# A change to a kernel

A Trainium2 kernel in raw Bass. Each change is traced through the code before it is run; then its result is given, and at the end why.

## The inputs

From the reference program:

~~~python
D_MODEL = 2048
BATCH = 1
SEQ = 256
DEPTH = 1
HEAD_DIM = 128
NSA_HEADS = 8
NSA_KV_HEADS = 2
CMP_LEN = 32
CMP_STRIDE = 16
CMP_HIDDEN = 2 * HEAD_DIM
SEL_BLOCK = 64
SEL_TOP_N = 16
NSA_WINDOW = 512
NSA_Q_CHUNK = 64
SWA_HEADS = 8
SWA_KV_HEADS = 2
SWA_WINDOW = 128
MOBA_HEADS = 8
MOBA_KV_HEADS = 2
MOBA_BLOCK = 256
MOBA_TOP_K = 3
MOBA_Q_CHUNK = 16
BAND_BLOCK = 128
N_BUCKETS = 32
BUCKET_MAX_DIST = 128
TOTAL_HEADS = NSA_HEADS + SWA_HEADS + MOBA_HEADS
N_BRANCHES = 3
MIX_WIDTH = NSA_HEADS * HEAD_DIM
D_FF = 4 * D_MODEL
RMS_EPS = 1e-6
NEG_INF = -1e30
FORCE_SCORE = 1e30
TINY = 1e-30
SPLIT_POINTS = tuple(int(v) for v in np.cumsum(SPLIT_SIZES)[:-1])
D_IN = sum(SPLIT_SIZES)
DEPTH_2 = 2
CHUNK = 64
Q_BLOCK = 128
NORM_EPS = 1e-6
A_HEADS = 8
A_HEAD_DIM = 128
IDX_HEADS = 16
IDX_DIM = 64
TOPK_MAX = 256
POOL_WINDOWS = (2, 4, 8, 16)
POOL_GROUP = 256
POOL_WIDTH = POOL_GROUP * len(POOL_WINDOWS)
C_HEADS = 8
Q_LORA = 512
KV_LORA = 256
QK_NOPE = 128
QK_ROPE = 64
def setup_inputs(seed=0):
    out = dict(first_inputs(seed))
    for name, value in second_inputs(seed + 1).items():
        if name != "x":
            out[name + "_2"] = value
    return out
def setup_inputs(seed=0):
    import zlib
    import numpy as np
    out = dict(_drawn_inputs(seed))
    spreads = {}
    factors = {'swa_sinks': 4.01,
     'norm_mix': 3.519,
     'q_norm_g_2': 8.0,
     'kv_norm_g_2': 4.335,
     'lru_ba_2': 200.0,
     'lru_bx_2': 153.408,
     'lru_conv_b_2': 64.0,
     'lru_wa_2': 35.768,
     'lru_lambda_2': 26.432,
     'lru_conv_w_2': 8.0,
     'lru_wx_2': 8.0}
    for name, (base, spread) in spreads.items():
        noise = np.random.default_rng([zlib.crc32(name.encode()), seed]).standard_normal(out[name].shape)
        drawn = base * np.exp(spread * noise) if base else spread * noise
        out[name] = jnp.asarray(drawn.astype(out[name].dtype))
    for name, factor in factors.items():
        out[name] = (out[name] * factor).astype(out[name].dtype)
    return out
~~~

## The kernel

This version passes the check below. Parts that the changes do not touch are left out, as marked.

~~~python
from contextlib import ExitStack
import numpy as np
import concourse.bass as bass
from concourse import mybir
F32 = mybir.dt.float32
F32R = mybir.dt.float32r
I32 = mybir.dt.int32
ALU = mybir.AluOpType
ACT = mybir.ActivationFunctionType
AX = mybir.AxisListType.X
P = 128
TOK = 256
D = 2048
# ... lines 14 to 19 left out
SPLIT = 4
# ... lines 21 to 23 left out
BW = 512
NCH = 8
BIAS_ROWS = 32
BIAS_IN = 16 * 2 * (P // BIAS_ROWS)
HEADS, KV = 8, 2
HD = 128
# ... lines 30 to 85 left out
def build_program(nc, d):
    with ExitStack() as ctx:
        def sb(name, shape, dt=F32):
            return ctx.enter_context(nc.sbuf_tensor(name, shape, dt))
        def sem(name):
            return ctx.enter_context(nc.semaphore(name))
        xres = sb("xres", [P, 2, D])
# ... lines 93 to 97 left out
        lh = (l_both[:, :, 0:TOK], l_both[:, :, TOK:2 * TOK])
# ... lines 99 to 104 left out
        ident = sb("ident_sb", [P, P])
# ... lines 106 to 112 left out
        main = sb("main", [P, 11136])
        ps = ctx.enter_context(nc.psum_tensor("ps", [P, 8, 512], F32))
        scr = nc.dram_tensor("bias_rows", [24, BIAS_ROWS, 384], F32, kind="Internal").ap()
        def view(tensor, off, *dims):
            n = int(np.prod(dims))
            v = tensor[:, off:off + n]
            if len(dims) == 2:
                v = v.rearrange("p (a b) -> p a b", a=dims[0])
            if len(dims) == 3:
                v = v.rearrange("p (a b c) -> p a b c", a=dims[0], b=dims[1])
            return v
        raw_in = [sem(f"raw_in{i}") for i in range(RING)]
        hi_done, lo_done, chunk_used = sem("hi_done"), sem("lo_done"), sem("chunk_used")
        acc_free = sem("acc_free")
        rows_ready = sem("rows_ready")
        tp_done, thi_done, lhs_ready = sem("tp_done"), sem("thi_done"), sem("lhs_ready")
        cleared = sem("cleared")
        thi_half, lhs_half = sem("thi_half"), sem("lhs_half")
# ... lines 131 to 136 stand in the diff
        cmp_sum = sem("cmp_sum")
        merged = sem("merged")
        dve_seq, squares_done, pool_seq = sem("dve_seq"), sem("squares_done"), sem("pool_seq")
        stat_v, stat_a = sem("stat_v"), sem("stat_a")
        tt_done, half_out, x_rows, xt_pe, xt_hi, xt_lo, norm_v = [sem(n) for n in (
            "tt_done", "half_out", "x_rows", "xt_pe", "xt_hi", "xt_lo", "norm_v")]
        post_v, post_a, next_v, next_a = [sem(n) for n in ("post_v", "post_a", "next_v", "next_a")]
        at_t, at_qk, at_s, at_l, at_mx, at_e, at_r, at_p = [sem("at_" + n) for n in ("t", "qk", "s", "l", "mx", "e", "r", "p")]
        at_pt, at_ptc, at_pv, at_pvg, at_ohi, at_o = [sem("at_" + n) for n in ("pt", "ptc", "pv", "pvg", "ohi", "o")]
        out_st = sem("out_st")
        pool_pe, pool_dve, pool_act, lru_pe, conv_ready = [sem(n) for n in ("pool_pe", "pool_dve", "pool_act", "lru_pe", "conv_ready")]
        sp_v, sp_a = sem("sp_v"), sem("sp_a")
        ix_rows, ix_t, ix_q, ix_s, ix_r, ix_d = [sem("ix_" + n) for n in ("rows", "t", "q", "s", "r", "d")]
        conv_a, conv_m, hid_hi, hid_ready = [sem(n) for n in ("conv_a", "conv_m", "hid_hi", "hid_ready")]
        aux_in, lru_v, lru_a, rope_v, rope_a = [sem(n) for n in ("aux_in", "lru_v", "lru_a", "rope_v", "rope_a")]
        mlp_a, mlp_hi, mlp_lo = sem("mlp_a"), sem("mlp_hi"), sem("mlp_lo")
        rb_v, rb_pe, rb_a, z_a, z_v, conv_z, conv_d = [sem(n) for n in ("rb_v", "rb_pe", "rb_a", "z_a", "z_v", "conv_z", "conv_d")]
        row0_pe, row0_free = [sem(n) for n in ("row0_pe", "row0_free")]
# ... lines 155 to 166 left out
        tp4 = ps[:, 4:6, :].rearrange("p a (b c) -> p (a b) c", b=2)
# ... lines 168 to 195 left out
        gwide = late[:, 0:D]
# ... lines 197 to 217 left out
        def load_block(sp, q, w, row0, col, width=BW, nch=NCH, k0=0, kt=2):
            for c in range(nch):
                rows = w[row0 + P * kt * c:row0 + P * kt * (c + 1), :]
# ... lines 221 to 224 left out
        def split_hi(act, q, ks):
            for k in ks:
# ... lines 227 to 232 left out
                nc.scalar.activation(w_hi[:, k % RING, 0:n], raw[:, k % RING, 0:n], ACT.Copy).then_inc(hi_done, 1)
# ... lines 234 to 258 left out
        def mm_half(pe, q, k, lhs, kts, out, tt, first, last, w=BW):
# ... lines 260 to 331 left out
        def turn(pe, t, rows, ready, n=4, tp=None):
# ... lines 333 to 366 left out
        def gains(name, layer=0):
            a = PACK[name] + 16 * layer
            return pk[:, a:a + 16]
# ... lines 370 to 398 left out
        def bank(T, kind, n):
# ... lines 400 to 402 left out
        def pe_attend(pe, us, n0, e0, g0, T, between=None):
# ... lines 404 to 450 left out
        def act_attend(act, us, n0, e0, g0, T, between=None):
            ends = [j for j, u in enumerate(us) if u.last]
            for i in range(len(us) + out_lag(T)):
# ... lines 454 to 476 left out
                if 0 <= j < len(us) and us[j].last:
                    u, g = us[j], g0 + ends.index(j)
                    act.wait_ge(at_pv, n0 + j + 1)
                    nc.scalar.activation(u.out[0], ps[:, bank(T, "bo", g), 0:TOK], ACT.Copy).then_inc(at_ohi, 1)
        def dve_attend(dve, us, n0, g0, T, chain, between=None, ahead=None):
            ends = [j for j, u in enumerate(us) if u.last]
            for i in range(len(us) + out_lag(T)):
# ... lines 484 to 519 left out
                if 0 <= j < len(us):
# ... lines 521 to 525 left out
                    nc.vector.tensor_copy(T["pt"][n % 2][0:kk, 0:w], ps[0:kk, bank(T, "bp", n), 0:w]).then_inc(at_ptc, 1)
# ... lines 527 to 544 left out
        parts_d = [view(main, a, 2, BW) for a in (3072, 8272, 9296)]
        PAD = 16
        pu, pa, pb = [view(late, 1088 * j, 4, PAD + TOK) for j in range(3)]
        pu1, pb1 = [view(m_rows[:, j], 0, 4, PAD + TOK) for j in range(2)]
        pool_out = ps[:, 6:8, :].rearrange("p a (b c) -> p (a b) c", b=2)
        inv_head = view(late, 3264, 4, PAD)
        score = late[:, 2944:3328]
        relu_h = [late[:, 3328 + 384 * j:3712 + 384 * j] for j in range(2)]
        sel_mask, lim = main[:, 4176:4560], main[:, 4560:4944]
        ki2, kiT = view(main, 10400, 2, P), main[:, 10656:10912]
        wi_s, top1, top0 = main[:, 10912:10944], main[:, 10944:10952], main[:, 10952:10960]
        macc = view(main, 0, 2, D)
        hid2 = view(main, 4096, 2, BW)
        z4 = view(main, 4096, 4, TOK)
        tp_first = ps[:, 2:4, :].rearrange("p a (b c) -> p (a b) c", b=2)
# ... lines 560 to 565 stand in the diff
        junk = [late[:, 2944 + BW * j:2944 + BW * (j + 1)] for j in range(2)]
        zc = view(main, 0, 2, CD_X)
        zx, zy = view(main, 1664, 2, 1024), view(main, 0, 2, BW)
        rr, ii = view(main, 1664, 8, TOK), view(main, 3712, 8, TOK)
        xin, xc = view(main, 5760, 8, 3 + TOK), view(main, 7832, 8, TOK)
        mul = view(main, 5760, 8, TOK)
        decay_a, gy = view(late, 0, 8, TOK), (view(late, 2048, 4, TOK), view(main, 3712, 4, TOK))
        zq, zkv = m_rows[:, :, 0:1536], l_rows[:, :, 1536:3584]
        parts_m = [macc[:, :, BW * b:BW * (b + 1)] for b in (1, 2, 3)]
        qrow, kr2, krT = m_rows[:, :, 3584:4096].rearrange("p t (h c) -> p t h c", h=8), view(cst, 0, 2, P), main[:, 10112:10368]
        krT = (krT, cst[:, 2 * P:4 * P])
        qrT = view(late, 3072, 4, TOK)
# ... lines 578 to 593 left out
        O2, O4, O6 = 2, 4, 6
        Q_AB, Q_ABO, Q_F0, Q_CD, Q_CDO, Q_F1 = 68, 79, 83, 107, 114, 118
        U_AB, U_ABO, U_F0, U_CD, U_CDO, U_F1 = 72, 83, 90, 114, 127, 134
# ... lines 597 to 600 left out
        ud = [Unit([zab[:, tt, HD * h:HD * (h + 1)] for tt in range(2)], [zab[:, tt, 1024 + HD * h:1024 + HD * (h + 1)] for tt in range(2)],
# ... lines 602 to 604 left out
        um = [Unit([zq[:, tt, 192 * h:192 * h + HD] for tt in range(2)], [zkv[:, tt, 256 * h:256 * h + HD] for tt in range(2)],
                   [zkv[:, tt, 256 * h + HD:256 * h + 2 * HD] for tt in range(2)], cmask2, (mh[0][:, h, :], mh[1][:, h, :]),
                   TD["qk"][h % 2][:, 0:TOK], TD["qk"][h % 2][:, TOK:2 * TOK], scale=SM_MLA,
                   rope=(qrT[:, h // 2, :], krT[h % 2]))
              for h in range(HEADS)]
        HALVES = [t + b for t in (0, T_O, T_X1) for b in range(4)] + [T_CD]
# ... lines 611 to 616 stand in the diff
        AB_BLOCKS += [(BW * j, BW) for j in range(6)]
        AB_POOL = 5
        CD_BLOCKS = ((0, 512), (512, 320), (832, 512), (1344, 512), (1856, 512), (2368, 512))
        CD_W, CD_QU, CD_Y1, CD_KU, CD_END = [O2 + n for n in (40, 42, 48, 56, 60)]
# ... lines 621 to 624 left out
        for b, plan in ((2, BOTH), (3, BOTH), (4, LAST)):
            s0 = sum(n is None for n, _ in A_ORDER)
# ... lines 627 to 636 left out
        AMID_A, AMID_B, AMID_C = (4, 1, 32), (36, 1, 48), (4, 2, 28)
        OUT_ORDER = [(b, 1) for b in (1, 2, 3)] + [(0, 1), (0, 0)] + [(b, 0) for b in (1, 2, 3)]
        OUT_PARTS, OUT_ENDS = 12, (20, 24, 28, 32)
        AMID_OUT = (0, 1, OUT_PARTS)
        R_M, R_AB, R_CD = 6, 11, 14
# ... lines 642 to 647 left out
        def _(sp):
# ... lines 649 to 655 left out
            sp.dma_start(ident[:], d["ident"]).then_inc(ident_in, 16)
            sp.dma_start(xres[:, :, 0:2 * P], x_cols(0, 2 * P)).then_inc(x_half, 16)
            sp.dma_start(pk[:, a:n], d["pack"][:, a:n]).then_inc(head_in, 16)
            sp.dma_start(raw[:, 0, 0:w], wi[0:P, c:c + w]).then_inc(w_first, 16)
            sp.dma_start(raw[:, 0, w:2 * w], wi[P:2 * P, c:c + w]).then_inc(raw_in[0], 16)
            sp.dma_start(xres[:, :, 2 * P:BW], x_cols(2 * P, BW)).then_inc(x_in[0], 16)
            sp.dma_start(raw[:, 1, 0:w], wi[2 * P:3 * P, c:c + w]).then_inc(w_second, 16)
            sp.dma_start(raw[:, 1, w:2 * w], wi[3 * P:4 * P, c:c + w]).then_inc(raw_in[1], 16)
            sp.dma_start(xres[:, :, BW:BW + 2 * P], x_cols(BW, BW + 2 * P)).then_inc(x_third, 16)
            load_block(sp, 0, wi, 4 * P, c, width=w, nch=1, k0=2)
            sp.dma_start(xres[:, :, BW + 2 * P:2 * BW], x_cols(BW + 2 * P, 2 * BW)).then_inc(x_in[1], 16)
# ... lines 667 to 672 left out
            for k in range(NCH, len(A_ORDER)):
                b, c = A_ORDER[k]
                if b is None:
                    rows = d["cmp_w1"][c // NCH][4 * P * (c % NCH):4 * P * (c % NCH + 1), :]
# ... lines 677 to 736 left out
            for tt in range(2):
                for h in range(2):
                    sp.wait_ge(x_rows, 24 + 4 * tt + 2 * h + 2)
                    sp.dma_start(d["out"][P * tt:P * (tt + 1), 2 * BW * h:2 * BW * (h + 1)],
                                 xres[:, tt, 2 * BW * h:2 * BW * (h + 1)]).then_inc(out_st, 16)
            sp.wait_ge(out_st, 64)
        @block.gpsimd
        def _(pool):
# ... lines 745 to 754 left out
            pool.dma_start(sinkb, d["swa_sinks"].to_broadcast([P, HEADS])).then_inc(small_in, 16)
# ... lines 756 to 759 left out
            pool.dma_start(scr, r_rows.unsqueeze(1).to_broadcast([24, BIAS_ROWS, 384])).then_inc(scr_st, 16)
# ... lines 761 to 776 left out
            pool.sem_inc(merged, 1)
            with pool.Fori(0, 2) as i:
                for e in range(2):
                    pool.wait_ge(acc_free, U_M + 8 + 2 * e + 2 + 4 * i)
                    o = main[:, bass.ds(2 * BW * e + 4 * BW * i, 2 * BW)].rearrange("p (t c) -> p t c", t=2)
                    nc.gpsimd.tensor_tensor(o, o, ybuf, ALU.add).then_inc(merged, 1)
            for n in range(4):
                pool.wait_ge(acc_free, U_M + 16 + 2 * n + 2)
                o = mix[n]
                nc.gpsimd.tensor_tensor(o, o, ybuf, ALU.add).then_inc(merged, 1)
            pool.wait_ge(chunk_used, 8 * Q_O)
            pool.dma_start(gwide, d["norm_final"].to_broadcast([P, D])).then_inc(gain_in, 16)
            pool.wait_ge(gain_in, 16)
            for b in range(4):
                pool.wait_ge(squares_done, 16 + 4 * b + 2)
# ... lines 792 to 800 stand in the diff
                    nc.gpsimd.tensor_tensor(o, o, g, ALU.mult).then_inc(merged, 1)
            def load_mixer_end(layer):
                pool.wait_ge(at_o, G_L if layer == 0 else G_ALL)
                pool.wait_ge(at_pv, N_L if layer == 0 else N_ALL)
                pool.dma_start(gpost_mix, d["mix_post"][layer:layer + 1, :].to_broadcast([P, D])).then_inc(gain_in, 16)
                pool.dma_start(fcw.rearrange("p a b -> p (a b)"), d["ffn_conv_w"][layer]).then_inc(gain_in, 16)
                pool.dma_start(fcb, d["ffn_conv_b"][layer]).then_inc(gain_in, 16)
            def load_ffn_gains(layer):
                pool.wait_ge(acc_free, (U_F0, U_F1)[layer])
                pool.dma_start(gpost_ffn, d["ffn_post"][layer:layer + 1, :].to_broadcast([P, D])).then_inc(gain_in, 16)
            pool.wait_ge(merged, 13)
# ... lines 812 to 814 left out
            pool.dma_start(inv_head.rearrange("p a b -> p (a b)"), d["inv_head"].to_broadcast([P, 64])).then_inc(aux_in, 16)
            pool.wait_ge(pool_dve, 2)
# ... lines 817 to 856 stand in the diff
            first_products(0, (0,), lh[1], w_hi)
# ... lines 858 to 865 stand in the diff
            turn_part(4, (x_third, 16)).then_inc(tp_half, 1)
            pe.wait_ge(thi_done, 1)
            pe.wait_ge(hi_first, 2)
            first_products(1, (0,), lh[0], w_hi)
            pe.wait_ge(lhs_ready, 1)
# ... lines 871 to 873 left out
            turn_part(6, (x_in[1], 16)).then_inc(tp_done, 1)
# ... lines 875 to 877 left out
            pe.wait_ge(lo_done, 2)
            first_products(1, (1,), lh[0], w_lo).then_inc(chunk_used, 1)
# ... lines 880 to 886 stand in the diff
            for c in range(3, NCH):
                if c % 2 == 0:
                    pe.wait_ge(lhs_half, c // 2 + 1)
                else:
                    pe.wait_ge(lhs_ready, c // 2 + 1)
# ... lines 892 to 909 left out
            def cmp_chunk(n, k):
                s, c = n // NCH, n % NCH
                if n == 0:
                    pe.wait_ge(lhs_ready, T_CMP + 1)
# ... lines 914 to 965 left out
            def merge_chunks(c0, c1):
                for c in range(c0, c1):
                    n, k = c // 12, c % 12
                    j = k if k < 8 else k - 8
                    rows, kts = lh if k < 8 else mh, (2 * j, 2 * j + 1)
# ... lines 971 to 1008 left out
            def mlp_group(q, u, r, first=False, last=False):
                for b in range(4):
                    hook = None
                    if first and b == 0:
                        def hook(c):
                            if c == 1:
                                turn(pe, T_O + 3, xres[:, :, 3 * BW:4 * BW], (acc_free, U_O + 4))
                    turned_block(pe, q + b, u + b, range(4) if b % 2 == 0 else range(4, 8), hook=hook,
                                 need=(lhs_ready, T_O) if first and b == 0 else None)
                for b in range(4):
                    hook = None
                    if last and b > 0:
                        def hook(b=b):
                            turn(pe, T_X1 + b - 1, xres[:, :, BW * (b - 1):BW * b], (merged, 9 + b))
# ... lines 1023 to 1029 stand in the diff
                pe.wait_ge(pool_dve, 1 + b)
                pe.wait_ge(raw_in[b], 16 * (Q_AB + AB_POOL + 1))
                pw = raw[:, b, :].rearrange("p (k c) -> p k c", k=4)
                for j in range(4):
                    o = (pool_out, tp4)[b][:, j, :]
# ... lines 1035 to 1041 left out
            def index_step(p):
                if p == 0:
                    pe.wait_ge(ix_rows, 1)
                    pe.wait_ge(pool_dve, 6)
                    pe.wait_ge(lhs_ready, T_PU + 2)
# ... lines 1047 to 1098 left out
            def mixer_out(q, o, u, r, us, n, e, g):
                pe_attend(pe, us, n, e, g, TD, lambda i: out_chunks(q, o, u, r, amid(AMID_OUT, i - 1), amid(AMID_OUT, i)))
                pe.wait_ge(at_qk, e + HEADS)
                out_chunks(q, o, u, r, OUT_PARTS, OUT_ENDS[0] - 4)
                pe.wait_ge(at_l, n + HEADS)
                pe.wait_ge(at_ptc, n + HEADS)
                pe.wait_ge(at_o, g + HEADS)
                out_chunks(q, o, u, r, OUT_ENDS[0] - 4, OUT_ENDS[2])
                pe.wait_ge(acc_free, u + 5)
# ... lines 1108 to 1143 left out
            def ffn(s, q, o, u, t, h, layer):
# ... lines 1145 to 1152 left out
                for g in range(2):
# ... lines 1154 to 1156 left out
                    if g == 0:
                        first_block(s, q, o, acc(0))
                        turned_block(pe, q + 1, u + 1, range(4, 8), k0=o, hook=first_turn)
                        pe.wait_ge(lhs_ready, t + 1)
# ... lines 1161 to 1219 left out
            pe.wait_ge(lhs_ready, T_CD + 2)
# ... lines 1221 to 1235 left out
            pe.wait_ge(lhs_ready, T_CD + 7)
# ... lines 1237 to 1242 left out
        def _(act):
# ... lines 1244 to 1255 left out
            def squares_m(b):
                for tt in range(2):
                    square(macc[:, tt, BW * b:BW * (b + 1)], ssp[:, tt, b:b + 1])
# ... lines 1259 to 1261 left out
            def scaled(b, u, used, dst, scale, par, w=BW, func=ACT.Copy, row0=None):
                act.wait_ge(*((chunk_used, used) if row0 is None else (row0_pe, row0)))
                for tt in range(2):
                    if tt == 1 and row0 is not None:
                        act.wait_ge(chunk_used, used)
                    i = nc.scalar.activation(dst(tt), acc(par, w)[:, tt, :], func, scale=scale[:, tt:tt + 1])
                    if tt == 0 and row0 is not None:
                        i.then_inc(row0_free, 1)
# ... lines 1270 to 1299 stand in the diff
                split_hi(act, 0, range(2 * j + 2, min(8, 2 * j + 4)))
            act.wait_ge(pack_in, 16)
            for j in range(4):
                split_hi(act, 0, (8 + j,))
                squares(xres[:, :, BW * j:BW * (j + 1)], j, ssp)
# ... lines 1305 to 1315 left out
            i.then_inc(thi_done, 1)
# ... lines 1317 to 1328 left out
            nc.scalar.activation(hgr.rearrange("p (s h) -> p s h", s=2), ps[0:60, 4:6, 0:256], ACT.Copy).then_inc(cmp_gelu, 1)
# ... lines 1330 to 1340 left out
            def bc_amid(plan, i):
                done, before = amid(plan, i - 1), amid(plan, i - 2)
# ... lines 1343 to 1355 left out
            def merge_amid(i):
                done, before = amid(AMID_C, i - 1), amid(AMID_C, i - 2) if i > 0 else 0
# ... lines 1358 to 1387 left out
            def mlp_group(q, u, r, last=False):
                for b in range(4):
# ... lines 1390 to 1392 left out
                    nc.scalar.activation(hid, ps[:, 4 * (b % 2):4 * (b % 2) + 4, TOK:2 * TOK], ACT.Copy).then_inc(mlp_a, 1)
                    split_hi(act, q + b, (12, 13))
                    act.wait_ge(rows_ready, r + b + 1)
                    nc.scalar.activation(mh[0][:, 4 * b:4 * b + 4, :], hid, ACT.Copy).then_inc(mlp_hi, 1)
# ... lines 1397 to 1457 left out
            def mixer_out(q, o, u, us, n, e, g):
                act_attend(act, us, n, e, g, TD, lambda i: split_hi(
                    act, q, range(o + (SPLIT if i == 0 else split_to(AMID_OUT, i - 1)), o + split_to(AMID_OUT, i))))
                at = split_to(AMID_OUT, HEADS + 3)
                for b, end in enumerate(OUT_ENDS[:3]):
                    to = end + SPLIT + b // 2 * 2
                    split_hi(act, q, range(o + at, o + to))
                    at = to
                    if b == 2:
                        sqrt_table()
                    act.wait_ge(acc_free, u + 3 + b + 1)
                    squares_m(b)
# ... lines 1470 to 1482 left out
            def x_hi(s, i, gain):
                b, tt = X_TURNS[i]
                act.wait_ge(xt_pe, 8 * s + i + 1)
                for j in range(4):
                    k = 4 * b + j
                    m = nc.scalar.activation(lh[0][:, k, P * tt:P * (tt + 1)], x_bank(i, j), ACT.Copy,
                                             scale=gain[:, k:k + 1])
# ... lines 1490 to 1512 left out
            def ffn(s, q, o, u, t, c0, layer):
                act.wait_ge(gain_in, 16 * (4 + 4 * layer))
                for g in range(2):
                    for j in range(4):
                        for val in range(2):
# ... lines 1518 to 1523 left out
                            else:
                                act.wait_ge(chunk_used, 8 * (q + b) + o + 8)
                                act.wait_ge(conv_d, cn)
                                nc.scalar.activation(z4, ps[:, 4 * val:4 * val + 4, TOK:2 * TOK], ACT.Copy).then_inc(z_a, 1)
# ... lines 1528 to 1541 left out
                            i.then_inc(thi_done if b == 0 else conv_z, 1)
                            split_hi(act, q + b, (o + 14, o + 15))
                            if b == 0:
                                act.wait_ge(rb_pe, layer + 1)
                                nc.scalar.activation(rbc, ps[:, 0, 0:TOK], ACT.Copy).then_inc(rb_a, 1)
                            if val:
                                n = (cn + 1) // 2
                                act.wait_ge(conv_ready, n)
                                nc.scalar.activation(mh[0][:, 4 * j:4 * j + 4, :], cg, ACT.Copy).then_inc(hid_hi, 1)
# ... lines 1551 to 1580 left out
            def splits(k0, k1):
                split_hi(act, Q_CD, range(O2 + k0, O2 + k1))
            def evict(n, used, dst, scale="rstd", w=BW, row0=None):
                scaled(0, 0, 8 * Q_CD + O2 + used, dst, ST[scale], (U_CD + n) % 2, w=w, row0=row0)
            def turned(t, to, func=ACT.Copy):
                act.wait_ge(tp_done, t + 1)
                nc.scalar.activation(to, tp4, func).then_inc(thi_done, 1)
# ... lines 1588 to 1607 left out
            nc.scalar.activation(half, ang, ACT.Sin, scale=0.5).then_inc(rope_a, 1)
# ... lines 1609 to 1621 left out
            lru_gates(3)
            splits(45, 48)
            act.wait_ge(tp_done, T_CD + 5)
# ... lines 1625 to 1636 stand in the diff
            nc.scalar.activation(mul, mul, ACT.Sqrt, scale=-1.0).then_inc(lru_a, 1)
            splits(53, 57)
            turned(T_CD + 5, qrT)
            def evict_kv(n):
                evict(9 + n, 57 + n, lambda tt: zkv[:, tt, BW * n:BW * (n + 1)], "rkv", row0=R_CD if n == 3 else None)
# ... lines 1642 to 1646 left out
            nc.scalar.activation(mh[0][:, 8:12, :], xc[:, 0:4, :], ACT.Copy).then_inc(lru_a, 1)
# ... lines 1648 to 1655 left out
            nc.scalar.activation(mh[0][:, 12:16, :], xc[:, 4:8, :], ACT.Copy).then_inc(lru_a, 1)
# ... lines 1657 to 1663 left out
        def _(dve):
            seq = [0]
            def chain(i):
                seq[0] += 1
                i.then_inc(dve_seq, 1)
                dve.wait_ge(dve_seq, seq[0])
# ... lines 1670 to 1676 left out
            def bias_rows():
# ... lines 1678 to 1680 left out
                nc.vector.tensor_tensor(tbc.rearrange("p h (s c) -> p h s c", s=2),
                                        ps[:, 7, 0:256].rearrange("p (s c h) -> p h s c", s=2, h=HEADS)[:, :, :, 0:N_CMP],
                                        ccon[:, 0:30].rearrange("p (s c) -> p s c", s=2).unsqueeze(1).to_broadcast([P, HEADS, 2, N_CMP]), ALU.add)
# ... lines 1684 to 1688 left out
            def windows():
                dve.wait_ge(tp_done, T_CMP + 1)
                for x in range(4):
                    a = tp4[:, x, 0:1]
                    win = bass.AP(a.tensor, a.offset, [a.ap[0], [1, CMP_LEN], [CMP_STRIDE, N_CMP]])
# ... lines 1694 to 1699 stand in the diff
                    s = slice(N_CMP * (x % 2), N_CMP * (x % 2 + 1))
# ... lines 1701 to 1708 stand in the diff
            def first_w_lo(k, j, done):
# ... lines 1710 to 1732 stand in the diff
                split_lo(dve, 0, range(2 * j + 2, min(8, 2 * j + 4)))
            dve.wait_ge(pack_in, 16)
# ... lines 1735 to 1788 left out
            def merge_ended(i):
                done, before = amid(AMID_C, i - 1), amid(AMID_C, i - 2) if i > 0 else 0
# ... lines 1791 to 1801 left out
            def branch_unit(q, e, u, dst, merges=None):
# ... lines 1803 to 1805 left out
                if merges is not None:
                    wait(dve, merged, merges)
# ... lines 1808 to 1890 left out
            def pool_sums(b):
                dve.wait_ge(aux_in, 16)
                dve.wait_ge(thi_done, T_PU + b + 1)
                dve.sem_inc(lhs_ready, 1)
# ... lines 1895 to 1978 left out
            def last_half(s, u, par, tt, old, gpost):
                if tt == 0:
                    dve.wait_ge(tt_done, s + 1)
                    dve.wait_ge(acc_free, u)
                    dve.wait_ge(gain_in, 16 * GAINS_IN[s])
                o = macc[:, tt, 3 * BW:4 * BW]
# ... lines 1985 to 1987 left out
                i = nc.vector.tensor_tensor(hid2[:, tt, :], o, gpost[:, 3 * BW:4 * BW], ALU.mult)
# ... lines 1989 to 1991 left out
                    chain(i)
            def post_rstd(s, tt):
# ... lines 1994 to 2003 stand in the diff
                for j in range(4):
                    k = 4 * b + j
# ... lines 2006 to 2012 left out
            def seam(s, q, o, k0, u, par, old, gpost, gain):
# ... lines 2014 to 2041 left out
                dve.wait_ge(squares_done, SQ_POST[s] + 16)
                chain(nc.vector.tensor_reduce(ST["tmp2"], ssp2, AX, ALU.add))
# ... lines 2044 to 2050 stand in the diff
                        n, to = done // 4 - 1, parts[done // 4 - 1]
                        if n < 2:
                            dve.wait_ge(row0_pe, r + n + 1)
                            nc.vector.tensor_copy(to[:, 0, :], acc(0)[:, 0, :]).then_inc(row0_free, 1)
                            dve.wait_ge(chunk_used, 8 * q + o + done)
                            nc.vector.tensor_copy(to[:, 1, :], acc(0)[:, 1, :]).then_inc(acc_free, 1)
                        else:
                            dve.wait_ge(chunk_used, 8 * q + o + done)
                            nc.vector.tensor_copy(to, acc(0)).then_inc(acc_free, 1)
                def out_amid(i):
                    split_lo(dve, q, range(o + (SPLIT if i == 0 else split_to(AMID_OUT, i - 1)), o + split_to(AMID_OUT, i)))
                dve_attend(dve, us, n, g, TD, chain, out_amid, out_ended)
                out_ended(HEADS + 4)
                out_amid(HEADS + 4)
                at = split_to(AMID_OUT, HEADS + 4)
                for b, end in enumerate(OUT_ENDS[:3]):
                    to = end + SPLIT + b // 2 * 2
                    split_lo(dve, q, range(o + at, o + to))
                    at = to
                    dve.wait_ge(chunk_used, 8 * q + o + end)
                    dve.wait_ge(acc_free, u + 3 + b)
                    to, a = macc[:, :, BW * b:BW * (b + 1)], acc((3 + b) % 2)
                    if b == 0:
# ... lines 2074 to 2079 stand in the diff
                for tt in range(2):
                    i = nc.vector.tensor_copy(rb[:, tt, :], ST["rstd"][:, tt:tt + 1].to_broadcast([P, P]))
                i.then_inc(rb_v, 1)
                for g in range(2):
                    for j in range(4):
                        for val in range(2):
# ... lines 2086 to 2088 left out
                            if b > 0:
# ... lines 2090 to 2094 left out
                                nc.vector.tensor_tensor(z4, z4, rbc.unsqueeze(1).to_broadcast([P, 4, TOK]), ALU.mult).then_inc(z_v, 1)
                            split_lo(dve, q + b, (o + 12, o + 13))
                            dst, z = cv if val else cg, tp_first if b == 0 else z4
                            dve.wait_ge(*((thi_done, t + 1) if b == 0 else (conv_z, cn - layer)))
# ... lines 2099 to 2107 left out
                            if b == 0:
                                dve.wait_ge(conv_d, cn + 1)
                                dve.sem_inc(lhs_ready, 1)
# ... lines 2111 to 2120 left out
                    for b in range(4):
                        x = q + 12 * g + 8 + b
                        if g == 1 and b == 3:
                            continue
                        split_lo(dve, x, range(o + 8, o + 12))
# ... lines 2126 to 2132 stand in the diff
            def tap(c, n):
                a = PACK["lru_w"] + 8 * c + n
                return pk[:, a:a + 1]
# ... lines 2136 to 2157 left out
            def splits(k0, k1):
                split_lo(dve, Q_CD, range(O2 + k0, O2 + k1))
            def taken(t):
                dve.wait_ge(thi_done, t + 1)
                dve.sem_inc(lhs_ready, 1)
# ... lines 2163 to 2177 left out
            def rotate(x1, x2, c, s, t1, t2, y1, y2, done):
# ... lines 2179 to 2183 left out
                y2(t1, t2, ALU.add).then_inc(done, 1)
# ... lines 2185 to 2242 left out
            dve.wait_ge(thi_done, T_CD + 8)
            dve.sem_inc(lhs_ready, 1)
            nc.vector.tensor_tensor(xc[:, 4:8, :], xc[:, 4:8, :], gy[1], ALU.mult).then_inc(lru_v, 1)
# ... lines 2246 to 2252 stand in the diff
            for tt in range(2):
                if tt == 1:
                    dve.wait_ge(chunk_used, 8 * (Q_F1 + 23) + O6 + 8)
                last_half(3, U_F1 + 23, (U_F1 + 3) % 2, tt, macc3, gpost_ffn)
# ... lines 2257 to 2301 left out
~~~

## The check

Each version is built for the chip and then run in the instruction-level simulator with its race detector on. The run must end, and the outputs must be finite and agree with the reference within bounds. A version can fail by a data race, a semaphore race, a deadlock, NaN or inf, wrong values, a read of memory that it has not written, or a refusal by the build. The simulator fills memory that was never written with NaN and refuses most reads of bytes that still belong to an earlier tile. The race detector takes semaphore waits and drains, with what follows from them, as order. Queue order serves between TensorE's matmuls and transposes, except in the row-tile case below; on another engine it does not order a compute instruction's write after an earlier compute instruction's read, whatever the distance. It also counts as data races, when nothing orders them, two engines on one PSUM bank and 32-partition quadrant, reads included; two matmuls from different row tiles of one tiling mode into one bank and quadrant; and two Pool instructions in which different Q7 cores both read or both write the same 16 partitions, the cores being counted from each operand's start partition. A wait on an engine's compute instruction covers its earlier compute instructions. Most reads of SBUF or PSUM bytes last written under another tensor's name are refused, padding included.

## Change 1, to the kernel above

~~~diff
--- before.py
+++ after.py
@@ -131,6 +131,8 @@
         x_in = [sem(f"x_in{i}") for i in range(4)]
         x_half, x_third, tp_half, w_first, w_second, hi_first, lo_first, pack_in = [
             sem(n) for n in ("x_half", "x_third", "tp_half", "w_first", "w_second", "hi_first", "lo_first", "pack_in")]
+        zeros_in, tp_tile, first_row = sem("zeros_in"), sem("tp_tile"), sem("first_row")
+        zeros = main[:, 0:P]
         head_in, ident_in, small_in, tb_in, scr_st, gain_in = sem("head_in"), sem("ident_in"), sem("small_in"), sem("tb_in"), sem("scr_st"), sem("gain_in")
         setup_pe, setup_dve = sem("setup_pe"), sem("setup_dve")
         cw_ready, cmp_gelu, cmp_pe, cmp_done = sem("cw_ready"), sem("cmp_gelu"), sem("cmp_pe"), sem("cmp_done")
@@ -560,6 +562,7 @@
         rb, rbc = view(main, 9472, 2, P), main[:, 9728:9984]
         FFN_ACC = ((0, 1, 2, 3), (0, 2, 3, 1))
         cg, cv = view(main, 5120, 4, TOK), view(main, 6144, 4, TOK)
+        scaled2 = view(main, 5120, 2, BW)
         fcw, fcb = view(main, 7168, 3, 64), main[:, 7360:7424]
         gpost_ffn = main[:, 7424:7424 + D]
         gpost_mix = late[:, 0:D]
@@ -611,6 +614,7 @@
         X_TURNS = [(0, 0), (1, 0), (0, 1), (1, 1), (2, 0), (2, 1), (3, 0), (3, 1)]
         SQ_POST, SQ_NEXT = (32, 48, 68, 84), (40, 56, 76)
         GAINS_IN = (4, 5, 8, 9)
+        SCALED = (2, 3, 2, 3)
         N_D, N_L, N_ALL = N_END, N_END + 8, N_END + 16
         G_D, G_L, G_ALL = G_END, G_END + 8, G_END + 16
         AB_BLOCKS = [(AB_KI + AB_TAIL * j, AB_TAIL) for j in range(3)] + [(AB_QI + BW * j, BW) for j in range(2)]
@@ -792,9 +796,9 @@
                 o = xres[:, :, BW * b:BW * (b + 1)]
                 g = gwide[:, BW * b:BW * (b + 1)].unsqueeze(1).to_broadcast([P, 2, BW])
                 nc.gpsimd.tensor_tensor(o, o, g, ALU.mult).then_inc(merged, 1)
-            def scaled_out(squares0, gwide, gains_in):
+            def scaled_out(squares0, gwide, gains_in, blocks):
                 pool.wait_ge(*gains_in)
-                for b in range(3):
+                for b in range(blocks):
                     pool.wait_ge(squares_done, squares0 + 2 * b + 2)
                     o = macc[:, :, BW * b:BW * (b + 1)]
                     g = gwide[:, BW * b:BW * (b + 1)].unsqueeze(1).to_broadcast([P, 2, BW])
@@ -817,40 +821,46 @@
             pool.dma_start(lim, d["chunk_lim"]).then_inc(aux_in, 16)
             pool_attend(pool, ud, N_D, TD)
             load_mixer_end(0)
-            scaled_out(32, gpost_mix, (gain_in, 16 * 4))
+            scaled_out(32, gpost_mix, (gain_in, 16 * 4), SCALED[0])
             load_ffn_gains(0)
-            scaled_out(48, gpost_ffn, (gain_in, 16 * 5))
+            scaled_out(48, gpost_ffn, (gain_in, 16 * 5), SCALED[1])
             pool.dma_start(cmask2, d["chunk_mask"]).then_inc(aux_in, 16)
             pool.dma_start(pos_i[:], d["positions"]).then_inc(aux_in, 16)
             pool.dma_start(freq_sb, d["freq"].to_broadcast([P, 32])).then_inc(aux_in, 16)
             pool_attend(pool, um, N_L, TD)
             load_mixer_end(1)
-            scaled_out(68, gpost_mix, (gain_in, 16 * 8))
+            scaled_out(68, gpost_mix, (gain_in, 16 * 8), SCALED[2])
             load_ffn_gains(1)
-            scaled_out(84, gpost_ffn, (gain_in, 16 * 9))
+            scaled_out(84, gpost_ffn, (gain_in, 16 * 9), SCALED[3])
         @block.tensor
         def _(pe):
-            pe.wait_ge(ident_in, 16)
-            def warm(n):
+            def warm(n, rows):
                 for j in range(n):
-                    nc.tensor.transpose(ps[:, 7, P * (j % 4):P * (j % 4 + 1)], ident[:], ident[:])
+                    nc.tensor.transpose(ps[:, 7, P * (j % 4):P * (j % 4 + 1)], rows, rows)
             def turn_x(j):
                 turn(pe, j, xres[:, :, BW * j:BW * (j + 1)], (x_in[j], 16))
+            def turn_tile(j):
+                for tt in range(2):
+                    m = nc.tensor.transpose(tp4[:, j % 4, tt * P:(tt + 1) * P], xres[:, tt, j * P:(j + 1) * P], ident[:])
+                return m
             def turn_part(j0, in_):
                 pe.wait_ge(*in_)
-                for j in (j0, j0 + 1):
-                    for tt in range(2):
-                        m = nc.tensor.transpose(tp4[:, j % 4, tt * P:(tt + 1) * P], xres[:, tt, j * P:(j + 1) * P], ident[:])
-                return m
+                turn_tile(j0)
+                return turn_tile(j0 + 1)
             def first_products(k, js, xs, w, first=False):
                 for j in js:
                     for tt in range(2):
                         m = nc.tensor.matmul(acc(0)[:, tt, :], xs[:, 2 * k + j, tt * P:(tt + 1) * P], w[:, k, BW * j:BW * (j + 1)],
                                              start=first, stop=False)
                 return m
-            warm(10)
-            turn_part(0, (x_half, 16)).then_inc(tp_half, 1)
-            pe.wait_ge(thi_half, 1)
+            pe.wait_ge(zeros_in, 1)
+            warm(15, zeros)
+            pe.wait_ge(ident_in, 16)
+            pe.wait_ge(x_half, 16)
+            turn_tile(0).then_inc(tp_tile, 1)
+            turn_tile(1).then_inc(tp_half, 1)
+            warm(6, ident[:])
+            pe.wait_ge(first_row, 1)
             pe.wait_ge(hi_first, 1)
             first_products(0, (0,), lh[0], w_hi, first=True)
             pe.wait_ge(lhs_half, 1)
@@ -858,8 +868,10 @@
             pe.wait_ge(lo_first, 1)
             first_products(0, (0,), lh[0], w_lo)
             turn_part(2, (x_in[0], 16)).then_inc(tp_done, 1)
+            pe.wait_ge(thi_half, 1)
             pe.wait_ge(hi_done, 1)
             first_products(0, (1,), lh[0], w_hi)
+            pe.wait_ge(lhs_half, 2)
             first_products(0, (1,), lh[1], w_hi)
             pe.wait_ge(lo_done, 1)
             first_products(0, (1,), lh[0], w_lo).then_inc(chunk_used, 1)
@@ -880,7 +892,7 @@
             pe.wait_ge(thi_half, 2)
             pe.wait_ge(hi_done, 3)
             first_products(2, (0, 1), lh[0], w_hi)
-            pe.wait_ge(lhs_half, 2)
+            pe.wait_ge(lhs_half, 3)
             first_products(2, (0, 1), lh[1], w_hi)
             pe.wait_ge(lo_done, 3)
             first_products(2, (0, 1), lh[0], w_lo).then_inc(chunk_used, 1)
@@ -1023,7 +1035,7 @@
                     mm_block(pe, q + 4 + b, u + 4 + b, O_ACC[b] if last else b, mh, need=(mlp_lo, r + 1) if b == 0 else None,
                              hook=hook, hook_at=3)
             mlp_group(Q_MLP, U_MLP, 0, first=True)
-            with pe.Fori(1, 3) as g:
+            for g in (1, 2):
                 mlp_group(Q_MLP + 8 * g, U_MLP + 8 * g, 4 * g)
             mlp_group(Q_MLP + 24, U_MLP + 24, 12, last=True)
             def pool_product(b):
@@ -1270,30 +1282,30 @@
                 i.then_inc(acc_free, 1)
             act.wait_ge(ident_in, 16)
             nc.scalar.activation(st[:, 82:83], ident[:, 0:1], ACT.Copy)
-            def first_hi(j, done):
-                for k in (j, j + 1):
+            def first_hi(js, done):
+                for k in js:
                     i = nc.scalar.activation(lh[0][:, k, :], tp4[:, k % 4, :], ACT.Copy, scale=gains("norm_mix")[:, k:k + 1])
                 i.then_inc(done, 1)
             def first_w_hi(k, j, done):
                 nc.scalar.activation(w_hi[:, k, BW * j:BW * (j + 1)], raw[:, k, BW * j:BW * (j + 1)], ACT.Copy).then_inc(done, 1)
+            act.wait_ge(w_first, 16)
+            first_w_hi(0, 0, hi_first)
             act.wait_ge(head_in, 16)
             act.wait_ge(tp_half, 1)
-            first_hi(0, thi_half)
-            act.wait_ge(w_first, 16)
-            first_w_hi(0, 0, hi_first)
+            first_hi((1,), thi_half)
             act.wait_ge(raw_in[0], 16)
             first_w_hi(0, 1, hi_done)
             act.wait_ge(w_second, 16)
             first_w_hi(1, 0, hi_first)
             act.wait_ge(tp_done, 1)
-            first_hi(2, thi_done)
+            first_hi((2, 3), thi_done)
             act.wait_ge(raw_in[1], 16)
             first_w_hi(1, 1, hi_done)
             act.wait_ge(tp_half, 2)
-            first_hi(4, thi_half)
+            first_hi((4, 5), thi_half)
             split_hi(act, 0, (2,))
             act.wait_ge(tp_done, 2)
-            first_hi(6, thi_done)
+            first_hi((6, 7), thi_done)
             split_hi(act, 0, range(3, 6))
             for j in range(2, 4):
                 turn_hi(act, j, tiles(lh, 4 * j), gains("norm_mix")[:, 4 * j:4 * j + 4])
@@ -1625,12 +1637,13 @@
             nc.scalar.activation(krT[0][0:ROPE, :], tp4[0:ROPE, 0, :], ACT.Copy)
             nc.scalar.activation(krT[1][ROPE:P, :], tp4[ROPE:P, 0, :], ACT.Copy).then_inc(thi_done, 1)
             evict(5, 44, lambda tt: zq[:, tt, 0:BW], "rq")
+            splits(48, 49)
             lru_exp()
-            splits(48, 49)
+            splits(49, 50)
             evict(6, 46, lambda tt: zq[:, tt, BW:2 * BW], "rq")
-            splits(49, 50)
+            splits(50, 51)
             lru_tanh()
-            splits(50, 52)
+            splits(51, 52)
             evict(7, 48, lambda tt: zq[:, tt, 2 * BW:3 * BW], "rq")
             splits(52, 53)
             act.wait_ge(lru_v, 3)
@@ -1694,6 +1707,7 @@
                     i = nc.vector.tensor_tensor(cwin[x].rearrange("p (l c) -> p l c", l=CMP_LEN), win,
                                                 post[:, x // 2, :].unsqueeze(2).to_broadcast([P, CMP_LEN, N_CMP]), ALU.add)
                 i.then_inc(cw_ready, 1)
+            nc.vector.memset(zeros, 0.0).then_inc(zeros_in, 1)
             def windows_lo():
                 dve.wait_ge(thi_done, T_CMP + 1)
                 for x in range(4):
@@ -1701,8 +1715,8 @@
                     i = nc.vector.tensor_tensor(ch[1][:, x // 2, :, s], cwin[x].rearrange("p (l c) -> p l c", l=CMP_LEN),
                                                 ch[0][:, x // 2, :, s].bitcast(F32), ALU.subtract)
                 i.then_inc(lhs_ready, 1)
-            def first_lo(j, done):
-                for k in (j, j + 1):
+            def first_lo(js, done):
+                for k in js:
                     i = nc.vector.scalar_tensor_tensor(lh[1][:, k, :], tp4[:, k % 4, :], gains("norm_mix")[:, k:k + 1],
                                                        lh[0][:, k, :].bitcast(F32), ALU.mult, ALU.subtract)
                 i.then_inc(done, 1)
@@ -1710,23 +1724,27 @@
                 nc.vector.tensor_tensor(w_lo[:, k, BW * j:BW * (j + 1)], raw[:, k, BW * j:BW * (j + 1)],
                                         w_hi[:, k, BW * j:BW * (j + 1)].bitcast(F32), ALU.subtract).then_inc(done, 1)
             dve.wait_ge(head_in, 16)
-            dve.wait_ge(thi_half, 1)
-            first_lo(0, lhs_half)
+            dve.wait_ge(tp_tile, 1)
+            nc.vector.tensor_scalar(lh[0][:, 0, :], tp4[:, 0, :], gains("norm_mix")[:, 0:1], None, ALU.mult).then_inc(first_row, 1)
+            dve.wait_ge(first_row, 1)
+            first_lo((0,), lhs_half)
             dve.wait_ge(hi_first, 1)
             first_w_lo(0, 0, lo_first)
+            dve.wait_ge(thi_half, 1)
+            first_lo((1,), lhs_half)
             dve.wait_ge(hi_done, 1)
             first_w_lo(0, 1, lo_done)
             dve.wait_ge(hi_first, 2)
             first_w_lo(1, 0, lo_first)
             dve.wait_ge(thi_done, 1)
-            first_lo(2, lhs_ready)
+            first_lo((2, 3), lhs_ready)
             dve.wait_ge(hi_done, 2)
             first_w_lo(1, 1, lo_done)
             dve.wait_ge(thi_half, 2)
-            first_lo(4, lhs_half)
+            first_lo((4, 5), lhs_half)
             split_lo(dve, 0, (2,))
             dve.wait_ge(thi_done, 2)
-            first_lo(6, lhs_ready)
+            first_lo((6, 7), lhs_ready)
             split_lo(dve, 0, range(3, 6))
             for j in range(2, 4):
                 turn_lo(dve, j, tiles(lh, 4 * j), gains("norm_mix")[:, 4 * j:4 * j + 4])
@@ -1994,10 +2012,15 @@
                 dve.wait_ge(post_a, 2 * s + tt + 1)
                 chain(nc.vector.reciprocal(ST["tmp1"][:, tt:tt + 1], ST["root2"][:, tt:tt + 1]))
             def normed(s, b, tt):
-                if b < 3:
-                    dve.wait_ge(merged, 13 + 3 * s + b + 1)
+                if b < SCALED[s]:
+                    dve.wait_ge(merged, 13 + sum(SCALED[:s]) + b + 1)
                 o = xres[:, tt, BW * b:BW * (b + 1)]
-                m = macc[:, tt, BW * b:BW * (b + 1)] if b < 3 else hid2[:, tt, :]
+                if b == 3:
+                    m = hid2[:, tt, :]
+                elif b < SCALED[s]:
+                    m = macc[:, tt, BW * b:BW * (b + 1)]
+                else:
+                    m = scaled2[:, tt, :]
                 nc.vector.scalar_tensor_tensor(o, m, ST["tmp1"][:, tt:tt + 1], o, ALU.mult, ALU.add).then_inc(x_rows, 1)
             def x_lo(s, i, gain):
                 b, tt = X_TURNS[i]
@@ -2044,7 +2067,7 @@
                 nc.vector.tensor_scalar(ST["tmp2"], ST["tmp2"], EPS, None, ALU.add).then_inc(next_v, 1)
                 dve.wait_ge(next_a, s + 1)
                 nc.vector.reciprocal(ST["rstd"], ST["root"]).then_inc(norm_v, 1)
-            def mixer_out(q, o, u, r, us, n, g, parts):
+            def mixer_out(q, o, u, r, us, n, g, parts, gains_in):
                 def out_ended(i):
                     done = amid(AMID_OUT, i - 1)
                     if i > 0 and done % 4 == 0 and done > amid(AMID_OUT, i - 2):
@@ -2074,6 +2097,10 @@
                         nc.vector.tensor_copy(to, a).then_inc(acc_free, 1)
                     else:
                         nc.vector.tensor_tensor(to, a, parts[b - 1], ALU.add).then_inc(acc_free, 1)
+                    if b == 2:
+                        dve.wait_ge(gain_in, 16 * gains_in)
+                        dve.wait_ge(acc_free, u + 4 + b)
+                        chain(nc.vector.tensor_tensor(scaled2, to, gpost_mix[:, BW * b:BW * (b + 1)].unsqueeze(1).to_broadcast([P, 2, BW]), ALU.mult))
             def ffn(q, o, u, t, c0, layer):
                 dve.wait_ge(gain_in, 16 * (4 + 4 * layer))
                 dve.wait_ge(norm_v, 2 * layer + 1)
@@ -2126,7 +2153,7 @@
                         store_m(8 * x + o + 8, u + 12 * g + 8 + b, FFN_ACC[g][b], b, g == 1)
                         split_lo(dve, x, range(o + 12, o + 16))
             macc3 = macc[:, :, 3 * BW:4 * BW]
-            mixer_out(Q_ABO, O2, U_ABO, R_AB, ud, N_D, G_D, parts_d)
+            mixer_out(Q_ABO, O2, U_ABO, R_AB, ud, N_D, G_D, parts_d, GAINS_IN[0])
             seam(0, Q_F0, O2, 2, U_ABO + 6, 0, parts_d[2], gpost_mix, gains("ffn_pre"))
             ffn(Q_F0, O2, U_F0, T_F0, 0, 0)
             seam(1, Q_CD, O2, 0, U_F0 + 23, (U_F0 + 3) % 2, macc3, gpost_ffn, gains("mix_pre", 1))
@@ -2246,7 +2273,7 @@
             splits(62, 64)
             dve.wait_ge(lru_a, 9)
             nc.vector.tensor_tensor(mh[1][:, 12:16, :], xc[:, 4:8, :], mh[0][:, 12:16, :].bitcast(F32), ALU.subtract).then_inc(lru_v, 1)
-            mixer_out(Q_CDO, O6, U_CDO, R_CD, um, N_L, G_L, parts_m)
+            mixer_out(Q_CDO, O6, U_CDO, R_CD, um, N_L, G_L, parts_m, GAINS_IN[2])
             seam(2, Q_F1, O6, 2, U_CDO + 6, 0, parts_m[2], gpost_mix, gains("ffn_pre", 1))
             ffn(Q_F1, O6, U_F1, T_F1, 16, 1)
             post_sums(3)
~~~

### Trace

1. The hunks in order.
- Names: semaphores `zeros_in`, `tp_tile`, `first_row`; `zeros = main[:, 0:P]`.
- `scaled2 = view(main, 5120, 2, BW)`, columns 5120..6143 of `main`; `SCALED = (2, 3, 2, 3)`.
- Pool `scaled_out` takes a block count, and four calls pass `SCALED[s]`; touches `merged`, `squares_done`.
- PE start: `warm(15, zeros)`, then `turn_tile(0)` raising `tp_tile`, `turn_tile(1)` raising `tp_half`, `warm(6, ident[:])`, and new waits on `first_row`, `thi_half`, `lhs_half`.
- PE: `lhs_half` 2 becomes 3 for chunk 2; a `Fori(1, 3)` becomes a Python loop.
- ACT start: `first_w_hi(0, 0, ...)` moves up, and `first_hi((1,), thi_half)` handles row tile 1 only.
- ACT: splits 48..51 move around `lru_exp`, `evict` and `lru_tanh`.
- DVE: memset of `zeros`; `first_lo` takes a tuple; a `tensor_scalar` writes `lh[0][:, 0, :]`.
- DVE `normed`, `mixer_out`: block 2 is scaled by DVE into `scaled2` for s = 0 and 2.

2. Zeros. DVE issues `nc.vector.memset(zeros, 0.0).then_inc(zeros_in, 1)`, and PE does `pe.wait_ge(zeros_in, 1)` before `warm(15, zeros)`. The bytes are written under the name `main` before the read. The memset does not depend on PE, so there is no cycle at this wait. The transposes write `ps[:, 7, ...]`, fp32 in and out, which is legal. Later writers of `main[:, 0:128]` in the setup are left out; nothing printed conflicts early.

3. Does the start deadlock? SP issues ident, x_half, head, w_first, raw_in[0] and so on without waiting on compute in the printed lines. ACT: w_first, `first_w_hi(0, 0)`, head_in, tp_half 1, `first_hi((1,))`. DVE: head_in, tp_tile 1, tensor_scalar, first_row 1, `first_lo((0,))` raising lhs_half to 1, hi_first 1, lo_first, thi_half 1, `first_lo((1,))` raising lhs_half to 2. PE: first_row, hi_first 1, lhs_half 1, lo_first 1, turn_part(2), thi_half 1, hi_done 1, lhs_half 2. Each wait is met by something earlier. The third increment comes from `first_lo((4, 5), lhs_half)`, matching the new 3. Counts close.

4. Which banks do the first tiles use? `ps` is `[P, 8, 512]` F32, one 2 KiB bank per second index. `tp4 = ps[:, 4:6, :].rearrange("p a (b c) -> p (a b) c", b=2)` gives index 2a + b, each 256 columns. So `tp4[:, 0, :]` is bank 4 columns 0..255, `tp4[:, 1, :]` is bank 4 columns 256..511, and indices 2 and 3 are bank 5. Row tiles 0 and 1 therefore share bank 4.

5. Who touches bank 4 between `tp_tile` and `tp_half`? PE runs `turn_tile(0).then_inc(tp_tile, 1)` and then, with no wait between them, `turn_tile(1).then_inc(tp_half, 1)`. The second call writes `tp4[:, 1, 0:128]` and `tp4[:, 1, 128:256]`, bank 4, all four quadrants. DVE runs `dve.wait_ge(tp_tile, 1)` and then a `tensor_scalar` reading `tp4[:, 0, :]`, bank 4, all four quadrants. Is there any order between the DVE read and the second pair of transposes? The read is released by tile 0's completion alone. `head_in` is a DMA semaphore and says nothing about tile 1. In the other direction PE first waits on `first_row` after `turn_tile(1)` and the warm transposes. So neither order is established. The columns are disjoint, but the Trainium skill's PSUM page says a collision is by bank and quadrant, whatever the columns, and the check counts it so.

6. Was this guarded before? The old DVE read waited for `thi_half`, which followed ACT's read, which followed `tp_half`, raised after both tiles. Then PE's next transposes went to bank 5. The change removes the gap that kept bank 4 to one engine at a time.

7. A second pair on bank 4: ACT waits `tp_half` 1 and reads `tp4[:, 1, :]` in `first_hi((1,), thi_half)`. DVE reads `tp4[:, 0, :]` in the tensor_scalar and again in `first_lo((0,), lhs_half)`, before its `dve.wait_ge(thi_half, 1)`. ACT waits on no DVE semaphore here, its printed waits being ident_in, w_first, head_in and tp_half. So an ACT read and a DVE read of one bank and quadrant are also unordered, and reads against reads count. `turn_part(2)` writes bank 5 and does not add a pair.

8. Values of the first row: DVE multiplies by `gains("norm_mix")[:, 0:1]`, as ACT did for its scale, and `first_lo((0,))` follows after `first_row`, so the same-engine read has its semaphore. PE's read of `lh[0][:, 0]` follows `first_row`. This part is ordered.

9. Pool counts: `merged` starts at 13, and the four calls add 2, 3, 2, 3. `normed` uses `13 + sum(SCALED[:s]) + b + 1`: s = 0 gives 14, 15; s = 1 gives 16..18; s = 2 gives 19, 20; s = 3 gives 21..23. These agree.

10. `scaled2`: the write waits `gain_in` 64 for layer 0 (norm_final plus three loads) and `acc_free` for block 2, then is chained before `normed` reads it. It overlaps `cg`, used later in `ffn`. Earlier holders of columns 5120..6143, the attention scratch among them, are partly in lines left out.

11. Splits: 48..52 are still each issued once in increasing order. Split 49 now precedes `evict(6, 46)`, as before; split 50 follows that eviction, as before. Only split 48 moves ahead of `lru_exp` and split 51 keeps its place before `evict(7, 48)`. The unrolled `mlp_group` gives the same arguments 1 and 2.
Correction to that: the sequence was 48 after `lru_exp`, 49 after `evict(6)`, then 50 and 51 after `lru_tanh`. Splits 49 and 50 therefore each move one place earlier. Chunk availability depends on ring lines left out, and no printed line blocks them.

12. Weighing: the PE write of tile 1 against DVE's read of tile 0 in bank 4 is unordered on every schedule and sits at the very start. The ACT and DVE reads of bank 4 come next. Nothing printed gives an earlier deadlock or unwritten read. The forecast is a data race, as a PSUM bank conflict.

Verdict before the run: it fails with a data race (chance of passing: 4 in 100).

### Result

The version failed with a data race.

~~~text
PsumBankConflict: PSUM bank conflict (core 0): DVE READ(ps) and the earlier PE WRITE(ps) both use PSUM bank 4, partitions 0-31, and nothing orders them: the earlier instruction is PE instruction #19 and engine DVE is only synchronized with PE instructions through #17.
Prior Instruction I-3098 :  PE Matmult out=[dt.float32@ps_set+2432:[[4096, 128], [1, 128]]] in=[dt.float32@ident_sb_set:[[128, 128], [1, 128]], dt.float32@xres_set+2176:[[4096, 128], [1, 128]]] start_tensor_calc=True stop_tensor_calc=True is_transpose=True tile_size=(128, 128) tile_position=(0, 0)  update:S[tp_half]++1
Current Instruction I-22640 : DVE TensorScalarPtr wait:S[tp_tile]>=1 out=[dt.float32r@l_both_set:[[8192, 128], [1, 256]]] in=[dt.float32@ps_set+2048:[[4096, 128], [1, 256]], dt.float32@pk_sb_set:[[182, 128], [1, 1]]] op0=AluOpType.mult reverse0=False op1=AluOpType.bypass reverse1=False apply_transpose=False is_tensor_scalar_addr=False is_scalar_tensor_tensor=False is_tensor_tensor_scan=False negate_second_output=False  update:S[first_row]++1
~~~

## Trying a fix

Step 5 found it: PE #19 at `ps` +2432 meets DVE's bank 4 read at +2048; step 7's pair follows. Row tile 1 needs another bank. Contrary to step 3, `c // 2 + 1` undercounts `lhs_half`; row 0 should count on `first_row`.

~~~diff
--- before.py
+++ after.py
@@ -564,4 +564,6 @@
         cg, cv = view(main, 5120, 4, TOK), view(main, 6144, 4, TOK)
         scaled2 = view(main, 5120, 2, BW)
+        first_tp = [tp4[:, k % 4, :] for k in range(8)]
+        first_tp[1] = ps[:, 6, 0:TOK]
         fcw, fcb = view(main, 7168, 3, 64), main[:, 7360:7424]
         gpost_ffn = main[:, 7424:7424 + D]
@@ -842,5 +844,5 @@
             def turn_tile(j):
                 for tt in range(2):
-                    m = nc.tensor.transpose(tp4[:, j % 4, tt * P:(tt + 1) * P], xres[:, tt, j * P:(j + 1) * P], ident[:])
+                    m = nc.tensor.transpose(first_tp[j][:, tt * P:(tt + 1) * P], xres[:, tt, j * P:(j + 1) * P], ident[:])
                 return m
             def turn_part(j0, in_):
@@ -864,5 +866,5 @@
             pe.wait_ge(hi_first, 1)
             first_products(0, (0,), lh[0], w_hi, first=True)
-            pe.wait_ge(lhs_half, 1)
+            pe.wait_ge(first_row, 2)
             first_products(0, (0,), lh[1], w_hi)
             pe.wait_ge(lo_first, 1)
@@ -872,5 +874,5 @@
             pe.wait_ge(hi_done, 1)
             first_products(0, (1,), lh[0], w_hi)
-            pe.wait_ge(lhs_half, 2)
+            pe.wait_ge(lhs_half, 1)
             first_products(0, (1,), lh[1], w_hi)
             pe.wait_ge(lo_done, 1)
@@ -893,5 +895,5 @@
             pe.wait_ge(hi_done, 3)
             first_products(2, (0, 1), lh[0], w_hi)
-            pe.wait_ge(lhs_half, 3)
+            pe.wait_ge(lhs_half, 2)
             first_products(2, (0, 1), lh[1], w_hi)
             pe.wait_ge(lo_done, 3)
@@ -1285,5 +1287,5 @@
             def first_hi(js, done):
                 for k in js:
-                    i = nc.scalar.activation(lh[0][:, k, :], tp4[:, k % 4, :], ACT.Copy, scale=gains("norm_mix")[:, k:k + 1])
+                    i = nc.scalar.activation(lh[0][:, k, :], first_tp[k], ACT.Copy, scale=gains("norm_mix")[:, k:k + 1])
                 i.then_inc(done, 1)
             def first_w_hi(k, j, done):
@@ -1718,5 +1720,5 @@
             def first_lo(js, done):
                 for k in js:
-                    i = nc.vector.scalar_tensor_tensor(lh[1][:, k, :], tp4[:, k % 4, :], gains("norm_mix")[:, k:k + 1],
+                    i = nc.vector.scalar_tensor_tensor(lh[1][:, k, :], first_tp[k], gains("norm_mix")[:, k:k + 1],
                                                        lh[0][:, k, :].bitcast(F32), ALU.mult, ALU.subtract)
                 i.then_inc(done, 1)
@@ -1728,5 +1730,5 @@
             nc.vector.tensor_scalar(lh[0][:, 0, :], tp4[:, 0, :], gains("norm_mix")[:, 0:1], None, ALU.mult).then_inc(first_row, 1)
             dve.wait_ge(first_row, 1)
-            first_lo((0,), lhs_half)
+            first_lo((0,), first_row)
             dve.wait_ge(hi_first, 1)
             first_w_lo(0, 0, lo_first)
~~~

Bank 4 then holds only row tile 0, which only DVE reads; bank 6 holds tile 1, whose ACT and DVE reads `thi_half` orders. PE reuses bank 4 only after `first_row` 2, and bank 6 likely only after `lhs_half` 1. The later `lhs_half` counts become those of the passing kernel. Risks lie in left-out lines: other holders of `zeros` and `scaled2`, and an early user of bank 6. A pass is likelier than not. Chance of passing: 75 in 100.

The patched version passed the check.

The run confirms that the bank conflict is gone and that no other fault stopped the patched version, which was not run on a chip. The patch cures the fault: bank 6 separates the tiles, no wait is added, and the early start stays at the price of a bank in use. The `lhs_half` edits were not tested alone; by the printed lines, raising the loop's `lhs_half` wait to `c // 2 + 2` was another place to mend that count. What the forecast says of bank 6's later use rests on left-out lines.

## Why change 1 failed

The rule comes from the Trainium skill's PSUM page and the check: two engines on one PSUM bank and 32-partition quadrant need an order, even at disjoint columns. Before the change, DVE's read came behind ACT's, and ACT's behind both tiles.

A chip would be harmed if the accesses coincide: the page gives `PSUM_COLLISION`, status 1004 and mostly wrong read data. Whether these two coincide on a chip is not run.

The trace in hindsight. Step 5, on step 4's bank arithmetic, decided it. Step 7's second pair, the ACT read of tile 1 against the DVE read of tile 0, was real by the code but not reported. The patched version does not have it, since those tiles lie in banks 6 and 4.

Step 11 is false at "split 49 now precedes `evict(6, 46)`, as before": 49 used to follow that eviction, and 48, 49 and 50 all move earlier. Its own correction gives the old order.

Step 3 is false at "Counts close". `first_lo((0,), lhs_half)` adds an increment, and only the wait for chunk 2 was raised to match it. At c = 4 the loop's wait is 3, which `first_lo((4, 5), lhs_half)` already reaches, although chunk 4 uses row tiles 8 and 9, which are turned later. The run stopped before this could be reported. The patched version's `first_lo((0,), first_row)` takes the extra increment off `lhs_half`.

Steps 2, 10 and 11 left doubts on left-out lines. The patch does not change the zeros, `scaled2` or the split order, so the simulator's pass settles those for the checker.

To carry over. When a semaphore is raised after one part of a PSUM bank so that another engine may start early, check which bank the producer's next writes and the other readers use, by bank and quadrant and not by column. When an increment is added to a shared semaphore, recount every later wait on it.
